# A change to a kernel

A Trainium2 kernel in raw Bass. Each change is traced through the code before it is run; then its result is given, and at the end why.

## The inputs

From the reference program:

~~~python
D_MODEL = 1024
BATCH = 1
SEQ = 1024
DEPTH = 1
HEAD_DIM = 64
N_SB_HEADS = 6
DIL_GROUPS = ((128, 1), (512, 4), (2048, 16))
HG = 2
N_DIL_HEADS = HG * len(DIL_GROUPS)
N_X_HEADS = 4
N_MEM = 256
D_FF = 2816
N_BUCKETS = 32
MAX_DISTANCE = 2048
Q_BLOCK = 128
EPS = 1e-6
N_BRANCH = 3
SB_W = N_SB_HEADS * HEAD_DIM
DIL_W = N_DIL_HEADS * HEAD_DIM
DIL_OUT_W = HG * HEAD_DIM
X_W = N_X_HEADS * HEAD_DIM
IN_COLS = 3 * SB_W + 3 * DIL_W + X_W + N_BRANCH * D_MODEL
kernel_name = "hybrid_gated_stickbreak_dilated_memory_macaron"
_drawn_inputs = setup_inputs
def setup_inputs(seed: int = 0) -> dict:
    key = jax.random.key(seed)
    ks = jax.random.split(key, 24)
    f32 = jnp.float32
    def w(k, shape, fan_in, mult=1.0):
        return jax.random.normal(k, shape, f32) * (mult * fan_in ** -0.5)
    def gain(k, shape):
        return 1.0 + 0.05 * jax.random.normal(k, shape, f32)
    return {
        "x": jax.random.normal(ks[0], (BATCH, SEQ, D_MODEL), f32),
        "mem": jax.random.normal(ks[1], (BATCH, N_MEM, D_MODEL), f32),
        "rel_bias": 0.2 * jax.random.normal(ks[2], (N_BUCKETS, N_DIL_HEADS), f32),
        "ffn1_norm": gain(ks[3], (DEPTH, D_MODEL)),
        "ffn1_w_gu": w(ks[4], (DEPTH, D_MODEL, 2 * D_FF), D_MODEL),
        "ffn1_w_down": w(ks[5], (DEPTH, D_FF, D_MODEL), D_FF),
        "mix_norm": gain(ks[6], (DEPTH, D_MODEL)),
        "mem_norm": gain(ks[7], (DEPTH, D_MODEL)),
        "w_in": w(ks[8], (DEPTH, D_MODEL, IN_COLS), D_MODEL),
        "w_mem_kv": w(ks[9], (DEPTH, D_MODEL, 2 * X_W), D_MODEL),
        "dil_q_gain": gain(ks[10], (DEPTH, HEAD_DIM)),
        "dil_k_gain": gain(ks[11], (DEPTH, HEAD_DIM)),
        "x_q_gain": gain(ks[12], (DEPTH, HEAD_DIM)),
        "x_k_gain": gain(ks[13], (DEPTH, HEAD_DIM)),
        "w_br_sb": w(ks[14], (DEPTH, SB_W, D_MODEL), SB_W),
        "w_br_dil": w(ks[15], (DEPTH, DIL_OUT_W, D_MODEL), DIL_OUT_W),
        "w_br_x": w(ks[16], (DEPTH, X_W, D_MODEL), X_W),
        "w_out": w(ks[17], (DEPTH, D_MODEL, D_MODEL), D_MODEL),
        "ffn2_norm": gain(ks[18], (DEPTH, D_MODEL)),
        "ffn2_w_gu": w(ks[19], (DEPTH, D_MODEL, 2 * D_FF), D_MODEL),
        "ffn2_w_down": w(ks[20], (DEPTH, D_FF, D_MODEL), D_FF),
    }
def setup_inputs(seed=0):
    import zlib
    import numpy as np
    out = dict(_drawn_inputs(seed))
    spreads = {}
    factors = {'rel_bias': 26.037,
     'ffn1_norm': 2.728,
     'mem_norm': 8.0,
     'dil_q_gain': 8.0,
     'dil_k_gain': 8.0,
     'x_q_gain': 8.0,
     'x_k_gain': 8.0,
     'ffn2_norm': 3.089}
    for name, (base, spread) in spreads.items():
        noise = np.random.default_rng([zlib.crc32(name.encode()), seed]).standard_normal(out[name].shape)
        drawn = base * np.exp(spread * noise) if base else spread * noise
        out[name] = jnp.asarray(drawn.astype(out[name].dtype))
    for name, factor in factors.items():
        out[name] = (out[name] * factor).astype(out[name].dtype)
    return out
~~~

## The kernel

This version passes the check below. Parts that the changes do not touch are left out, as marked.

~~~python
from contextlib import ExitStack
import numpy as np
import concourse.bass as bass
from concourse import mybir
P = 128
D = 1024
S = 1024
DT = D // P
FF = 2816
FT = FF // P
MEM = 256
MB = MEM // P
HD = 64
HS, HDL, HX = 6, 6, 4
NG = 3
EPS = 1e-6
NEG = -1e30
GT = 2
NGRP = FT // GT
NRAW, NW = 2, 4
AHEAD = 2
BODY = 6 * GT
U_MEM = 0
U_FFN1 = U_MEM + 4
FFN_UNITS = 3 * FT
U_SB = U_FFN1 + FFN_UNITS
U_DIL = U_SB + 9
U_QX = U_DIL + 9
U_MERGE = U_QX + 2
U_OUT = U_MERGE + 4 * DT
U_FFN2 = U_OUT + DT
UNITS = U_FFN2 + FFN_UNITS
BR = (HS * HD + 2 * HD + HX * HD) // P
BR_OF = ((0, 3), (3, 4), (4, 6))
STRIP = 15 * P
G2_AT, G0_AT, G1_AT = 0, 8 * P, 10 * P
DIL = ((128, 1), (512, 4), (2048, 16))
TOE = 1152
F32 = mybir.dt.float32
F32R = mybir.dt.float32r
ALU = mybir.AluOpType
ACT = mybir.ActivationFunctionType
AX = mybir.AxisListType
PROJ = [("norm", MEM), ("norm", MEM), ("turn", MEM), ("turn", MEM)]
PROJ += [("copy", S), ("copy", S), ("turn", S)] * 3
PROJ += [("norm", S)] * 6 + [("turn", S)] * 3 + [("norm", S)] * 2
PR_SB, PR_DIL, PR_QX = 4, 13, 22
def count_before(kinds, n):
    return sum(k in kinds for k, _ in PROJ[:n])
def bank_pieces(lo, hi):
    return [(a, b) for a, b in ((lo, min(hi, 512)), (max(lo, 512), hi)) if a < b]
def layer(nc, x, mem, weights, gains, head_gains, rel_bias, consts, onehot, out):
    ctx = ExitStack()
    with ctx:
        base = -(-nc.sbuf_base // 64) * 64
        def at(name, off, shape, dt=F32):
            return nc.alloc_sbuf_tensor_at(name, shape, dt, offset=base + off)
        def sem(name):
            return ctx.enter_context(nc.semaphore(name))
        K = 1024
        XT = 0
        HH, HL = 32 * K, 64 * K
        RAW = 96 * K
        WH, WL = RAW + 4 * K * NRAW, RAW + 4 * K * (NRAW + NW)
        MISC = WL + 4 * K * NW
        AR = MISC + 10 * K
# ... lines 67 to 137 left out
        ps = ctx.enter_context(nc.psum_tensor("ps", [P, 4, 1024], F32))
        x_keep = nc.dram_tensor("x_keep", (P, DT * S), F32, kind="Internal").ap()
        toe_keep = nc.dram_tensor("toe_keep", (2, P, NG * TOE), F32, kind="Internal").ap()
# ... lines 141 to 154 left out
        silu_done, glu_done, a_hi_done, a_ready = sem("silu_done"), sem("glu_done"), sem("a_hi_done"), sem("a_ready")
        down_done, down_added = sem("down_done"), sem("down_added")
        pr_copied, pr_sq_done = sem("pr_copied"), sem("pr_sq_done")
        pr_aux, pr_ln, pr_rstd, pr_final = sem("pr_aux"), sem("pr_ln"), sem("pr_rstd"), sem("pr_final")
# ... lines 159 to 164 left out
        xa_z, xa_max, xa_sub, xa_exp, xa_sum, xa_rden, xa_prob = (
            sem(f"xa_{n}") for n in ("z", "max", "sub", "exp", "sum", "rden", "prob"))
        xa_turned, xa_pT, xa_pv, xa_o = (sem(f"xa_{n}") for n in ("turned", "pT", "pv", "o"))
        o_hi_done, o_split = sem("o_hi_done"), sem("o_split")
# ... lines 169 to 172 left out
        y_turned, y_ready, y_out = sem("y_turned"), [sem("y_ready0"), sem("y_ready1")], [sem("y_out0"), sem("y_out1")]
        def after(eng, s, value):
            if not isinstance(value, int) or value > 0:
                eng.wait_ge(s, value)
        def at_turn(k, i, step=BODY):
            return k if i is None else step * i + k
        def o_tile(i):
            return o_sb[:, i, :] if i < 3 else o_dil[:, :] if i == 3 else o_x[:, i - 4, :]
        def merged_tile(m):
            return merged[:, m, :] if m < 6 else merged2[:, m - 6, :]
        def v_dil(g):
            return d_v[:, g] if g < 2 else d_v2
        def proj_dest(n):
            if n < 2:
                return mkT[:, n, :]
            if n < 4:
                return mv[:, :, (n - 2) * P:(n - 1) * P]
            if n < PR_DIL:
                return (sb_q[:, :], sb_k[:, :], sb_v[:, :, :])[(n - 4) % 3]
            if n < PR_DIL + 6:
                return d_qk[:, n - PR_DIL, :]
            if n < PR_QX:
                return v_dil(n - PR_DIL - 6)[:, :, :]
            return x_q[:, n - PR_QX, :]
        def proj_gain(n):
            return 3 if n < 2 else 0 if n < PR_DIL + 3 else 1 if n < PR_QX else 2
        def sum_count(s):
            head, i = divmod(s, 8)
            return head * 13 + (1 + 2 * i if i < 7 else 13)
        def ps_flat(lo, hi):
            return ps[:, 0:2, :].rearrange("p a b -> p (a b)")[:, lo:hi]
        def d_chunks(n):
            return sum(-(-len(dilated_plan(i % 8)[1]) // 4) for i in range(n))
# ... lines 206 to 244 left out
        def _(act):
            def split_hi(k, i=None):
                if i is None and k >= UNITS:
                    return
                act.wait_ge(raw_in[k % NRAW], 16 * (at_turn(k // NRAW, i, BODY // NRAW) + 1))
                after(act, unit_done, at_turn(k, i) - NW + 1)
                nc.scalar.activation(w_hi[:, k % NW].rearrange("p a b -> p (a b)"), raw[:, k % NRAW, :],
                                     ACT.Copy).then_inc(hi_done, 1)
            def square(r, k):
                sq, acc, rB, hf = norm_bufs[r // 2]
                if k > 2:
                    act.wait_ge(acc_done, 7 * r + k - 2)
                nc.scalar.activation(sq[:, k % 2, :] if k else acc[:], xT[:, k, :], ACT.Square).then_inc(sq_done, 1)
            def norm(r):
                sq, acc, rB, hf = norm_bufs[r // 2]
                act.wait_ge(ss_done, r + 1)
                nc.scalar.activation(rB[:], ps[:, 0, :], ACT.Ln, bias=eps_d[:, 0:1]).then_inc(ln_done, 1)
                act.wait_ge(ln_done, r + 1)
                nc.scalar.activation(rB[:], rB[:], ACT.Exp, scale=-0.5).then_inc(rstd_done, 1)
                for k in range(DT):
                    act.wait_ge(hf_done, 8 * r + k + 1)
                    nc.scalar.activation(h_hi[:, k, :], hf[:, k % 2, :], ACT.Copy).then_inc(h_hi_done, 1)
            def ffn_tile(k, t, i=None):
                split_hi(k + AHEAD, i)
                act.wait_ge(unit_done, at_turn(k, i) + 1)
                after(act, glu_done, at_turn(t, i, 2 * GT) - 1)
                nc.scalar.activation(silu[:, t % 2, :], ps[:, 0, :], ACT.Silu).then_inc(silu_done, 1)
                split_hi(k + 1 + AHEAD, i)
# ... lines 273 to 285 left out
            def proj(n, u):
                split_hi(u + AHEAD)
                kind, w = PROJ[n]
                if kind == "norm":
                    i = count_before(("norm",), n)
                    act.wait_ge(pr_copied, n + 1)
                    if i:
                        act.wait_ge(pr_aux, count_before(("norm", "turn"), n))
                    nc.scalar.activation(pr_sq[:, 0:w], proj_dest(n), ACT.Square).then_inc(pr_sq_done, 1)
            def proj_aux(n):
                kind, w = PROJ[n]
                if kind == "norm":
                    i, a = count_before(("norm",), n), count_before(("norm", "turn"), n)
                    act.wait_ge(pr_aux, a + 1)
                    after(act, pr_final, a)
                    nc.scalar.activation(pr_rs[:, 0:w], ps[:, 3, 0:w], ACT.Ln, bias=eps_h[:, 0:1]).then_inc(pr_ln, 1)
                    act.wait_ge(pr_ln, i + 1)
                    nc.scalar.activation(pr_rs[:, 0:w], pr_rs[:, 0:w], ACT.Exp, scale=-0.5).then_inc(pr_rstd, 1)
            def projections(n0, n1, u0):
                for n in range(n0, n1):
                    proj(n, u0 + n - n0)
                    if n > n0:
                        proj_aux(n - 1)
                proj_aux(n1 - 1)
# ... lines 310 to 334 left out
            for k in range(DT):
                act.wait_ge(down_added, DT * (NGRP - 1) + k + 1)
                square(1, k)
            norm(1)
            act.wait_ge(h_ready, 16)
            act.dma_start(x_keep[:, :], xT[:, :, :].rearrange("p k s -> p (k s)")).then_inc(x_kept, 16)
            def sb_explog(s):
                a = (7 - s % 8) * P
                act.wait_ge(sb_z, s + 1)
                after(act, sb_sp_ready, s - 1)
                nc.scalar.activation(sb_l[:, s % 2, a:], ps[:, s % 2, a:], ACT.Abs).then_inc(sb_abs, 1)
                act.wait_ge(sb_abs, s + 1)
                nc.scalar.activation(sb_l[:, s % 2, a:], sb_l[:, s % 2, a:], ACT.Exp, scale=-1.0).then_inc(sb_exp, 1)
                act.wait_ge(sb_exp, s + 1)
                nc.scalar.activation(sb_l[:, s % 2, a:], sb_l[:, s % 2, a:], ACT.Ln, bias=1.0).then_inc(sb_ln, 1)
            def sb_weights(s):
                a = (7 - s % 8) * P
                act.wait_ge(sb_cum, s + 1)
                after(act, sb_av, s - 1)
                nc.scalar.activation(sb_a[:, s % 2, a:], ps[:, s % 2, a:], ACT.Exp).then_inc(sb_a_ready, 1)
            for pair in range(3):
# ... lines 356 to 369 left out
            for n in range(16):
# ... lines 371 to 378 left out
                for c in range(-(-len(blocks) // 4)):
                    w = min(4, len(blocks) - 4 * c) * P
                    act.wait_ge(d_turned, chunks + 1)
                    after(act, d_pv, chunks - 1)
                    nc.scalar.activation(d_pT[:, chunks % 2, 0:w], ps[:, 2, (chunks % 2) * 512:(chunks % 2) * 512 + w],
                                         ACT.Copy).then_inc(d_pT_ready, 1)
# ... lines 385 to 397 left out
            for m in range(DT):
                u = U_MERGE + 4 * m
                for b in range(3):
                    split_hi(u + b + AHEAD)
                    act.wait_ge(unit_done, u + b + 1)
                    if b:
                        after(act, gated_sum, 2 * (m - 1) + b)
                    else:
                        after(act, gated, 3 * (m - 1) + 1)
                    nc.scalar.activation(gate[:, b, :], ps[:, b, :], ACT.Sigmoid).then_inc(gate_done, 1)
                split_hi(u + 3 + AHEAD)
# ... lines 409 to 418 left out
            for b in range(0, 8, 2):
                act.wait_ge(y_turned, b + 1)
                after(act, y_out[0], 16 * (b // 2))
                nc.scalar.activation(y_nat[:, 0, :], ps[:, 0, :], ACT.Copy).then_inc(y_ready[0], 1)
        def d_out(dve, n):
            hh, b = divmod(n, 8)
            dve.wait_ge(d_pv, d_chunks(n + 1))
            nc.vector.tensor_copy(o_dil[hh * HD:hh * HD + HD, b * P:(b + 1) * P],
                                  ps[hh * HD:hh * HD + HD, 3, (n % 2) * 512:(n % 2) * 512 + P]).then_inc(d_o, 1)
        @block.vector
        def _(dve):
            def split_lo(k, i=None):
                if i is None and k >= UNITS:
                    return
                dve.wait_ge(hi_done, at_turn(k, i) + 1)
                nc.vector.tensor_tensor(w_lo[:, k % NW].rearrange("p a b -> p (a b)"), raw[:, k % NRAW, :],
                                        w_hi[:, k % NW].rearrange("p a b -> p (a b)").bitcast(F32),
                                        ALU.subtract).then_inc(split_done, 1)
            def square_sum(r, k):
                sq, acc, rB, hf = norm_bufs[r // 2]
                dve.wait_ge(sq_done, 8 * r + k + 1)
                if k > 1:
                    dve.wait_ge(acc_done, 7 * r + k - 1)
                nc.vector.tensor_tensor(acc[:], acc[:], sq[:, k % 2, :], ALU.add).then_inc(acc_done, 1)
# ... lines 443 to 455 left out
            def glu_tile(k, t, slot, i=None):
                split_lo(k - 1 + AHEAD, i)
                split_lo(k + AHEAD, i)
                count = at_turn(t, i, 2 * GT)
                dve.wait_ge(unit_done, at_turn(k, i) + 1)
                dve.wait_ge(silu_done, count + 1)
                after(dve, a_ready, count - 1)
                nc.vector.scalar_tensor_tensor(out=glu[:, t % 2, :], in0=silu[:, t % 2, :], scalar=0.5, in1=ps[:, 1, :],
                                               op0=ALU.mult, op1=ALU.mult).then_inc(glu_done, 1)
# ... lines 465 to 469 left out
            def add_down(g, k, i=None, finish=None):
                for m in range(DT):
                    if m < DT - 1:
                        dve.wait_ge(down_done, at_turn((DT - 1) * g + m + 1, i, 2 * (DT - 1)))
                    else:
                        dve.wait_ge(unit_done, at_turn(k + 1, i))
                    nc.vector.tensor_tensor(xT[:, m, :], xT[:, m, :], ps[:, 2 + m % 2, :], ALU.add).then_inc(down_added, 1)
                    if finish:
                        finish(m)
# ... lines 479 to 493 left out
            def proj(n, u):
                split_lo(u + AHEAD)
                kind, w = PROJ[n]
                dve.wait_ge(unit_done, u + 1)
                if kind == "turn":
                    after(dve, pr_aux, count_before(("norm", "turn"), n))
                    nc.vector.tensor_copy(pr_vT[:, 0:w], ps[:, n % 2, 0:w]).then_inc(pr_copied, 1)
                elif kind == "copy" and (n - PR_SB) % 3 == 0:
                    nc.vector.tensor_scalar(proj_dest(n), ps[:, n % 2, :], HD ** -0.5, None, ALU.mult).then_inc(pr_copied, 1)
                else:
                    nc.vector.tensor_copy(proj_dest(n), ps[:, n % 2, 0:w]).then_inc(pr_copied, 1)
            def proj_aux(n):
                kind, w = PROJ[n]
                i, a = count_before(("norm",), n), count_before(("norm", "turn"), n)
                if kind == "norm":
                    dve.wait_ge(pr_rstd, i + 1)
                    c = proj_gain(n)
                    nc.vector.scalar_tensor_tensor(out=proj_dest(n), in0=proj_dest(n), scalar=hg[:, c:c + 1],
                                                   in1=pr_rs[:, 0:w], op0=ALU.mult, op1=ALU.mult).then_inc(pr_final, 1)
                elif kind == "turn":
                    dve.wait_ge(pr_aux, a + 1)
                    nc.vector.tensor_copy(proj_dest(n), ps[:, 2, 0:w].rearrange("p (b c) -> p b c", c=P)).then_inc(pr_final, 1)
            def projections(n0, n1, u0):
                for n in range(n0, n1):
                    proj(n, u0 + n - n0)
                    if n > n0:
                        proj_aux(n - 1)
                proj_aux(n1 - 1)
            nc.vector.memset(eps_d[:], D * EPS).then_inc(consts_ready, 1)
            nc.vector.memset(eps_h[:], HD * EPS).then_inc(consts_ready, 1)
            nc.vector.memset(rel[32:33, :], NEG).then_inc(consts_ready, 1)
            dve.wait_ge(gain_in, 16)
            nc.vector.tensor_scalar(g32[:], g_raw[:], float(D) ** 0.5, None, ALU.mult).then_inc(gains_ready, 1)
            dve.wait_ge(hgain_in, 16)
            nc.vector.tensor_scalar(hg[:, 0:1], hg_raw[:, 0:1], 1.0, None, ALU.mult).then_inc(gains_ready, 1)
            nc.vector.tensor_scalar(hg[:, 1:2], hg_raw[:, 1:2], 8.0, None, ALU.mult).then_inc(gains_ready, 1)
            nc.vector.tensor_scalar(hg[:, 2:3], hg_raw[:, 2:3], 1.0, None, ALU.mult).then_inc(gains_ready, 1)
            nc.vector.tensor_scalar(hg[:, 3:4], hg_raw[:, 3:4], 8.0, None, ALU.mult).then_inc(gains_ready, 1)
            dve.wait_ge(gains_ready, 5)
            dve.wait_ge(m_rs_done, 2)
            for b in range(MB):
                nc.vector.tensor_scalar(m_nat[:, b, :], m_nat[:, b, :], m_rs[:, b:b + 1], None, ALU.mult).then_inc(m_scaled, 1)
            for q in range(NG):
                dve.wait_ge(toe_done, q + 1)
                nc.vector.tensor_copy(toe[:, q * TOE:q * TOE + 1024], ps[0:2, q, :]).then_inc(toe_kept, 1)
            nc.vector.tensor_copy(toe[:, :].rearrange("p (g n) -> p g n", g=NG)[:, :, 1024:TOE],
                                  ps[0:2, 3, 0:NG * P].rearrange("p (g n) -> p g n", g=NG)).then_inc(toe_kept, 1)
            for k in range(DT):
                dve.wait_ge(m_turned, k // 4 + 1)
                nc.vector.tensor_scalar(mT[:, k, :], ps[:, k // 4, (k % 4) * MEM:(k % 4 + 1) * MEM],
                                        g32[:, 3, k:k + 1], None, ALU.mult).then_inc(mT_done, 1)
            for k in range(DT):
                dve.wait_ge(mT_hi_done, k + 1)
                nc.vector.tensor_tensor(mT_lo[:, k, :], mT[:, k, :], mT_hi[:, k, :].bitcast(F32),
                                        ALU.subtract).then_inc(mT_split, 1)
            split_lo(0)
            split_lo(1)
            projections(0, 4, U_MEM)
            for b in range(8):
                dve.wait_ge(x_turned, b + 1)
                nc.vector.tensor_copy(xT[:, :, b * P:(b + 1) * P], ps[:, b % 2, :].rearrange("p (k s) -> p k s", s=P)
                                      ).then_inc(xT_done, 1)
            for k in range(1, DT):
                square_sum(0, k)
            norm_rest(0, 0)
            dve.wait_ge(toe_out, 32)
            ffn(0, U_FFN1, lambda m: square_sum(1, m - 1) if m > 1 else None)
            square_sum(1, DT - 1)
            norm_rest(1, 1)
            def sb_softplus(s):
                a = (7 - s % 8) * P
                dve.wait_ge(sb_ln, s + 1)
                if s >= 2:
                    dve.wait_ge(sb_cum, s - 1)
                    dve.wait_ge(sb_sum_ready, sum_count(s - 2))
                nc.vector.scalar_tensor_tensor(out=sb_sp[:, s % 2, a:], in0=ps[:, s % 2, a:], scalar=0.0,
                                               in1=sb_l[:, s % 2, a:], op0=ALU.max, op1=ALU.add).then_inc(sb_soft, 1)
                dve.wait_ge(sb_soft, s + 1)
                nc.vector.tensor_tensor(sb_sp[:, s % 2, a:a + P], sb_sp[:, s % 2, a:a + P], causal,
                                        ALU.mult).then_inc(sb_sp_ready, 1)
            def sb_out(head):
                r = (head % 2) * HD
                dve.wait_ge(sb_av, 8 * head + 8)
                nc.vector.tensor_copy(o_sb[r:r + HD, head // 2, :], ps[r:r + HD, 2, :]).then_inc(sb_o, 1)
            for pair in range(3):
                if pair == 0:
                    dve.wait_ge(x_kept, 16)
                projections(PR_SB + 3 * pair, PR_SB + 3 * pair + 3, U_SB + 3 * pair)
                s0 = 16 * pair
                for s in range(s0, s0 + 16):
                    sb_softplus(s)
                    if s == s0 + 8:
                        sb_out(2 * pair)
                sb_out(2 * pair + 1)
            projections(PR_DIL, PR_QX, U_DIL)
            dve.wait_ge(bias_in, 16 * 2 * 7)
            gap_done = 0
            for n in range(16):
                hh, b = divmod(n, 8)
                segs, blocks = dilated_plan(b)
                lo, hi = segs[0][0], segs[-1][1]
                dve.wait_ge(d_z, n + 1)
                if n > 1:
                    dve.wait_ge(d_turned, d_chunks(n - 1))
                if n:
                    dve.wait_ge(d_exp, n)
                if len(segs) == 1:
                    nc.vector.tensor_tensor_reduce(d_p[:, n % 2, lo:hi], ps_flat(lo, hi), bias[:, hh, lo:hi], 1.0, -3e38,
                                                   ALU.add, ALU.max, b_max[:, 0:1]).then_inc(d_biased, 1)
                else:
                    for c, d in segs:
                        nc.vector.tensor_tensor(d_p[:, n % 2, c:d], ps_flat(c, d), bias[:, hh, c:d], ALU.add).then_inc(d_gap, 1)
                    nc.vector.memset(d_p[:, n % 2, segs[0][1]:segs[1][0]], NEG).then_inc(d_gap, 1)
                    gap_done += 3
                    dve.wait_ge(d_gap, gap_done)
                    nc.vector.tensor_reduce(b_max[:, 0:1], d_p[:, n % 2, lo:hi], AX.X, ALU.max).then_inc(d_biased, 1)
                dve.wait_ge(d_biased, n + 1)
                nc.vector.tensor_scalar(b_nmax[:], b_max[:], -1.0, None, ALU.mult).then_inc(d_negmax, 1)
                dve.wait_ge(d_exp, n + 1)
                after(dve, d_prob, n)
                nc.vector.reciprocal(b_rden[:], b_den[:]).then_inc(d_rden, 1)
                dve.wait_ge(d_rden, n + 1)
                nc.vector.tensor_scalar(d_p[:, n % 2, lo:hi], d_p[:, n % 2, lo:hi], b_rden[:, 0:1], None,
                                        ALU.mult).then_inc(d_prob, 1)
                if n:
                    d_out(dve, n - 1)
            d_out(dve, 15)
            projections(PR_QX, PR_QX + 2, U_QX)
            for n in range(8):
                h, half = divmod(n, 2)
                r = (h % 2) * HD
                z = ps[:, 0, :].rearrange("p (b m) -> p b m", b=4)
                dve.wait_ge(xa_z, n + 1)
                after(dve, xa_prob, n)
                nc.vector.tensor_reduce(x_max[:], z, AX.X, ALU.max).then_inc(xa_max, 1)
                dve.wait_ge(xa_max, n + 1)
                if n:
                    dve.wait_ge(xa_turned, 2 * n)
                nc.vector.tensor_tensor(x_p[:], z, x_max[:].unsqueeze(2).to_broadcast([P, 4, MEM]),
                                        ALU.subtract).then_inc(xa_sub, 1)
                dve.wait_ge(xa_exp, n + 1)
                nc.vector.tensor_reduce(x_den[:], x_p[:], AX.X, ALU.add).then_inc(xa_sum, 1)
                dve.wait_ge(xa_sum, n + 1)
                nc.vector.reciprocal(x_rden[:], x_den[:]).then_inc(xa_rden, 1)
                dve.wait_ge(xa_rden, n + 1)
                nc.vector.tensor_tensor(x_p[:], x_p[:], x_rden[:].unsqueeze(2).to_broadcast([P, 4, MEM]),
                                        ALU.mult).then_inc(xa_prob, 1)
                dve.wait_ge(xa_pv, n + 1)
                nc.vector.tensor_copy(o_x[r:r + HD, h // 2, 512 * half:512 * half + 512],
                                      ps[r:r + HD, 2, 0:512]).then_inc(xa_o, 1)
            for i in range(BR):
                dve.wait_ge(o_hi_done, i + 1)
                nc.vector.tensor_tensor(oM_lo[:, i, :], o_tile(i), oM_hi[:, i, :].bitcast(F32),
                                        ALU.subtract).then_inc(o_split, 1)
            for m in range(DT):
                u = U_MERGE + 4 * m
                for q in range(4):
                    split_lo(u + q + AHEAD)
                for b in range(3):
                    pair = (3, 0, 1)[b]
                    dve.wait_ge(gate_done, 3 * m + b + 1)
                    if b < 2:
                        dve.wait_ge(br_done, 2 * m + b + 1)
                    else:
                        dve.wait_ge(unit_done, u + 4)
                    to = merged_tile(m) if b == 0 else gate[:, b, :]
                    nc.vector.tensor_tensor(to, gate[:, b, :], ps[:, pair, :], ALU.mult).then_inc(gated, 1)
                for b in range(1, 3):
                    dve.wait_ge(gated, 3 * m + 3)
                    if b == 2:
                        dve.wait_ge(gated_sum, 2 * m + 1)
                    nc.vector.tensor_tensor(merged_tile(m), merged_tile(m), gate[:, b, :], ALU.add).then_inc(gated_sum, 1)
            for m in range(DT):
                dve.wait_ge(mg_hi_done, m + 1)
                nc.vector.tensor_tensor(h_lo[:, m, :], merged_tile(m), h_hi[:, m, :].bitcast(F32),
                                        ALU.subtract).then_inc(mg_split, 1)
            dve.wait_ge(x_back_in, 16)
            dve.wait_ge(mg_split, DT)
            for m in range(DT):
                split_lo(U_OUT + m + AHEAD)
                dve.wait_ge(unit_done, U_OUT + m + 1)
                nc.vector.tensor_tensor(xT[:, m, :], x_back[:, m, :], ps[:, 2 + m % 2, :], ALU.add).then_inc(x_added, 1)
                if m > 1:
                    square_sum(2, m - 1)
            square_sum(2, DT - 1)
            norm_rest(2, 2)
            ffn(1, U_FFN2)
            for b in range(1, 8, 2):
                dve.wait_ge(y_turned, b + 1)
                after(dve, y_out[1], 16 * (b // 2))
                nc.vector.tensor_copy(y_nat[:, 1, :], ps[:, 1, :]).then_inc(y_ready[1], 1)
        @block.tensor
        def _(pe):
            def mm(o, a, b, start, stop):
                return pe.matmul(o, a, b, start=start, stop=stop, skip_group_check=True)
            def product(pair, slot, hi, lo, width, tiles=DT, w0=0, there=None):
                halves = [(c, min(c + 512, width)) for c in range(0, width, 512)]
                for k in range(tiles):
                    if there:
                        there(k)
                    first, final = k == 0, k == tiles - 1
                    for c, d in halves:
                        mm(ps[:, pair, c:d], w_hi[:, slot, w0 + k, :], hi(k)[:, c:d], first, False)
                        mm(ps[:, pair, c:d], w_hi[:, slot, w0 + k, :], lo(k)[:, c:d], False, False)
                    for c, d in halves:
                        last = mm(ps[:, pair, c:d], w_lo[:, slot, w0 + k, :], hi(k)[:, c:d], False, final)
                return last
            def hh(k):
                return h_hi[:, k, :]
            def hl(k):
                return h_lo[:, k, :]
            def gate_up(k, t, i=None, there=None):
                for part in range(2):
                    pe.wait_ge(split_done, at_turn(k, i) + part + 1)
                    after(pe, (silu_done, glu_done)[part], at_turn(t, i, 2 * GT))
                    product(part, (k + part) % NW, hh, hl, S, there=there if part == 0 else None).then_inc(unit_done, 1)
            def down(g, k, slot, i=None):
                pe.wait_ge(split_done, at_turn(k, i) + GT)
                pe.wait_ge(a_ready, at_turn(GT * g, i, 2 * GT) + GT)
                for m in range(DT):
                    pair = 2 + m % 2
                    after(pe, down_added, at_turn(DT * g, i, 2 * DT) + max(m - 1, 0))
                    for q in range(GT):
                        s = (k + q) % NW
                        for c in (0, 512):
                            mm(ps[:, pair, c:c + 512], w_hi[:, s, m, :], a_hi[:, slot + q, c:c + 512], q == 0, False)
                            mm(ps[:, pair, c:c + 512], w_hi[:, s, m, :], a_lo[:, slot + q, c:c + 512], False, False)
                        for c in (0, 512):
                            last = mm(ps[:, pair, c:c + 512], w_lo[:, s, m, :], a_hi[:, slot + q, c:c + 512], False, q == GT - 1)
                    if m < DT - 1:
                        last.then_inc(down_done, 1)
                    else:
                        last.then_inc(unit_done, GT)
            def ffn(f, u0, r):
                t0, g0, u1 = FT * f, NGRP * f, u0 + 2 * GT
                gate_up(u0, t0, there=lambda k: pe.wait_ge(h_ready, 8 * r + k + 1))
                for q in range(1, GT):
                    gate_up(u0 + 2 * q, t0 + q)
                with pe.Fori(0, (NGRP - 1) // 2) as i:
                    for half in range(2):
                        k = u1 + 3 * GT * half
                        for q in range(GT):
                            gate_up(k + 2 * q, t0 + GT * (1 + half) + q, i)
                        down(g0 + half, k + 2 * GT, GT * half, i)
                down(g0 + NGRP - 1, u0 + FFN_UNITS - GT, 0)
            def norm_sum(r):
                acc = norm_bufs[r // 2][1]
                pe.wait_ge(acc_done, 7 * r + 7)
                for c in (0, 512):
                    last = mm(ps[:, 0, c:c + 512], ones, acc[:, c:c + 512], True, True)
                last.then_inc(ss_done, 1)
            def proj(n, u, hi, lo, there=None):
                kind, w = PROJ[n]
                pe.wait_ge(split_done, u + 1)
                if n >= 2:
                    pe.wait_ge(pr_copied, n - 1)
                product(n % 2, u % NW, hi, lo, w, there=there).then_inc(unit_done, 1)
            def proj_aux(n):
                kind, w = PROJ[n]
                i, a = count_before(("norm",), n), count_before(("norm", "turn"), n)
                if kind == "norm":
                    pe.wait_ge(pr_sq_done, i + 1)
                    after(pe, pr_final, a)
                    for c in range(0, w, 512):
                        d = min(w, c + 512)
                        last = mm(ps[:, 3, c:d], head_ones, pr_sq[:, c:d], True, True)
                    last.then_inc(pr_aux, 1)
                elif kind == "turn":
                    pe.wait_ge(pr_copied, n + 1)
                    after(pe, pr_final, a)
                    for b in range(w // P):
                        last = pe.transpose(ps[:, 2, b * P:(b + 1) * P], pr_vT[:, b * P:(b + 1) * P], ident)
                    last.then_inc(pr_aux, 1)
            def projections(n0, n1, u0, hi, lo, there=None):
                for n in range(n0, n1):
                    proj(n, u0 + n - n0, hi, lo, there if n == n0 else None)
                    if n > n0:
                        proj_aux(n - 1)
                proj_aux(n1 - 1)
            pe.wait_ge(onehot_in, 16)
            pe.wait_ge(rel_in, 16)
            pe.wait_ge(consts_ready, 3)
            for g in range(NG):
                for c in (0, 512):
                    mm(ps[0:2, g, c:c + 512], rel[:, 2 * g:2 * g + 2], oh[:, g * TOE + c:g * TOE + c + 512], True, True)
                last = mm(ps[0:2, 3, g * P:(g + 1) * P], rel[:, 2 * g:2 * g + 2],
                          oh[:, g * TOE + 1024:(g + 1) * TOE], True, True)
                last.then_inc(toe_done, 1)
            pe.wait_ge(toe_kept, NG + 1)
            pe.wait_ge(cst_in, 16)
            pe.wait_ge(m_scaled, MB)
            for k in range(DT):
                for b in range(MB):
                    last = pe.transpose(ps[:, k // 4, (k % 4) * MEM + b * P:(k % 4) * MEM + (b + 1) * P],
                                        m_nat[:, b, k * P:(k + 1) * P], ident)
                if k % 4 == 3:
                    last.then_inc(m_turned, 1)
            pe.wait_ge(mT_done, DT)
            projections(0, 4, U_MEM, lambda k: mT_hi[:, k, :], lambda k: mT_lo[:, k, :],
                        there=lambda k: pe.wait_ge(mT_split, k + 1))
            pe.wait_ge(pr_copied, 4)
            pe.wait_ge(pr_final, 4)
            for b in range(8):
                pe.wait_ge(x_in[b], 16)
                if b >= 2:
                    pe.wait_ge(xT_done, b - 1)
                for k in range(DT):
                    last = pe.transpose(ps[:, b % 2, k * P:(k + 1) * P], x_nat[:, b, k * P:(k + 1) * P], ident)
                last.then_inc(x_turned, 1)
            norm_sum(0)
            ffn(0, U_FFN1, 0)
            norm_sum(1)
            def sb_scores(s):
                head, j = s // 8, 7 - s % 8
                r = (head % 2) * HD
                after(pe, sb_a_ready, s - 1)
                for c, d in bank_pieces(j * P, S):
                    last = mm(ps[:, s % 2, c:d], sb_k[r:r + HD, j * P:(j + 1) * P], sb_q[r:r + HD, c:d], True, False)
                last.then_inc(sb_z, 1)
            def sb_cumulate(s):
                j = 7 - s % 8
                pe.wait_ge(sb_sp_ready, s + 1)
                if j < 7:
                    pe.wait_ge(sb_sum_ready, sum_count(s - 1))
                for c, d in bank_pieces(j * P, S):
                    mm(ps[:, s % 2, c:d], neg_tri, sb_sp[:, s % 2, c:d], False, False)
                for c, d in bank_pieces((j + 1) * P, S):
                    mm(ps[:, s % 2, c:d], neg_ones, sb_sum[:, s % 2, c:d], False, False)
                mm(ps[:, s % 2, j * P:(j + 1) * P], ident, neg_mask, False, True).then_inc(sb_cum, 1)
            def sb_values(s):
                head, j = s // 8, 7 - s % 8
                r = (head % 2) * HD
                pe.wait_ge(sb_a_ready, s + 1)
                if j == 7:
                    after(pe, sb_o, head)
                for c, d in bank_pieces(j * P, S):
                    last = mm(ps[r:r + HD, 2, c:d], sb_v[:, j, r:r + HD], sb_a[:, s % 2, c:d], j == 7 or (j == 3 and c < 512), j == 0)
                last.then_inc(sb_av, 1)
            for pair in range(3):
                there = (lambda k: pe.wait_ge(h_ready, 8 + k + 1)) if pair == 0 else None
                after(pe, sb_o, 2 * pair)
                projections(PR_SB + 3 * pair, PR_SB + 3 * pair + 3, U_SB + 3 * pair, hh, hl, there)
                pe.wait_ge(pr_copied, PR_SB + 3 * pair + 3)
                pe.wait_ge(pr_final, count_before(("norm", "turn"), PR_SB + 3 * pair + 3))
                s0 = 16 * pair
                sb_scores(s0)
                for s in range(s0, s0 + 16):
                    if s + 1 < s0 + 16:
                        sb_scores(s + 1)
                    if s > s0:
                        sb_values(s - 1)
                    sb_cumulate(s)
                sb_values(s0 + 15)
            pe.wait_ge(sb_o, 6)
            projections(PR_DIL, PR_QX, U_DIL, hh, hl)
            pe.wait_ge(pr_copied, PR_QX)
            pe.wait_ge(pr_final, count_before(("norm", "turn"), PR_QX))
            def d_scores(n):
                head, b = divmod(n, 8)
                r = head * HD
                after(pe, d_biased, n)
                q = lambda g: d_qk[r:r + HD, g, b * P:(b + 1) * P]
                kk = lambda g, c, d: d_qk[r:r + HD, 3 + g, c:d]
                a = (7 - b) * P
                for c, d in bank_pieces(a, 1024):
                    mm(ps_flat(c, d), q(2), kk(2, c - a, d - a), True, True)
                lo = max(b - 1, 0)
                mm(ps_flat(G0_AT + (lo - b + 1) * P, G0_AT + 2 * P), q(0), kk(0, lo * P, (b + 1) * P), True, True)
                for i in range(min(b, 4) + 1):
                    last = mm(ps_flat(G1_AT + i * P, G1_AT + (i + 1) * P), q(1), kk(1, (b - i) * P, (b - i + 1) * P), True, True)
                last.then_inc(d_z, 1)
            def d_values(n):
                head, b = divmod(n, 8)
                r = head * HD
                blocks = dilated_plan(b)[1]
                chunk0 = d_chunks(n)
                nch = -(-len(blocks) // 4)
                pe.wait_ge(d_prob, n + 1)
                for c in range(nch + 1):
                    if c < nch:
                        ch = chunk0 + c
                        after(pe, d_pT_ready, ch - 1)
                        for i, (at_, _, _) in enumerate(blocks[4 * c:4 * c + 4]):
                            col = (ch % 2) * 512 + i * P
                            last = pe.transpose(ps[:, 2, col:col + P], d_p[:, n % 2, at_:at_ + P], ident)
                        last.then_inc(d_turned, 1)
                    if c:
                        ch = chunk0 + c - 1
                        pe.wait_ge(d_pT_ready, ch + 1)
                        if c == 1:
                            after(pe, d_o, n - 1)
                        for i, (_, g, kb) in enumerate(blocks[4 * c - 4:4 * c]):
                            last = mm(ps[r:r + HD, 3, (n % 2) * 512:(n % 2) * 512 + P], v_dil(g)[:, kb, r:r + HD],
                                      d_pT[:, ch % 2, i * P:(i + 1) * P], c == 1 and i == 0, 4 * c - 4 + i == len(blocks) - 1)
                        last.then_inc(d_pv, 1)
            d_scores(0)
            for n in range(16):
                if n + 1 < 16:
                    d_scores(n + 1)
                d_values(n)
            pe.wait_ge(d_o, 16)
            projections(PR_QX, PR_QX + 2, U_QX, hh, hl)
            pe.wait_ge(pr_copied, PR_QX + 2)
            pe.wait_ge(pr_final, count_before(("norm", "turn"), PR_QX + 2))
            for n in range(8):
                h, half = divmod(n, 2)
                r = (h % 2) * HD
                after(pe, xa_sub, n)
                for b in range(4):
                    q0 = (4 * half + b) * P
                    last = mm(ps[:, 0, b * MEM:(b + 1) * MEM], x_q[r:r + HD, h // 2, q0:q0 + P], mkT[r:r + HD, h // 2, :], True, True)
                last.then_inc(xa_z, 1)
                pe.wait_ge(xa_prob, n + 1)
                after(pe, xa_pT, 2 * n)
                for mb in range(MB):
                    for b in range(4):
                        last = pe.transpose(ps[:, 1, mb * 512 + b * P:mb * 512 + (b + 1) * P], x_p[:, b, mb * P:(mb + 1) * P], ident)
                    last.then_inc(xa_turned, 1)
                after(pe, xa_o, n)
                for mb in range(MB):
                    pe.wait_ge(xa_pT, 2 * n + mb + 1)
                    last = mm(ps[r:r + HD, 2, 0:512], mv[:, mb, h * HD:(h + 1) * HD], x_pT[:, mb, :], mb == 0, mb == MB - 1)
                last.then_inc(xa_pv, 1)
            pe.wait_ge(xa_o, 8)
            for m in range(DT):
# ... lines 919 to 929 left out
                for b in range(3):
                    if b == 0:
                        after(pe, gated, 3 * (m - 1) + 1)
                    else:
                        pe.wait_ge(gate_done, 3 * m + b)
# ... lines 935 to 945 left out
            ffn(1, U_FFN2, 2)
            pe.wait_ge(down_added, 16 * NGRP)
            for b in range(8):
                after(pe, y_ready[b % 2], b // 2)
                for k in range(DT):
                    last = pe.transpose(ps[:, b % 2, k * P:(k + 1) * P], xT[:, k, b * P:(b + 1) * P], ident)
                last.then_inc(y_turned, 1)
def dilated_plan(b):
    g2 = [((7 - b + k) * P, 2, k) for k in range(b + 1)]
    g0 = [(G0_AT + (k - b + 1) * P, 0, k) for k in range(max(b - 1, 0), b + 1)]
    g1 = [(G1_AT + i * P, 1, b - i) for i in range(min(b, 4) + 1)]
    end = G1_AT + (min(b, 4) + 1) * P
    segs = [((7 - b) * P, end)] if b else [(7 * P, 8 * P), (9 * P, end)]
    return segs, g2 + g0 + g1
def dilated_windows():
    back = TOE - 1 - P
    return ([(2, G2_AT, 8 * P, back - 7 * P), (0, G0_AT, 2 * P, back - P)]
            + [(1, G1_AT + i * P, P, back - i * P) for i in range(5)])
def t5_bucket(dist):
    exact, last, farthest = 16, 31, 2048
    if dist < exact:
        return dist
    f = np.float32
    large = exact + int(f(np.log(f(dist) / f(exact))) / f(np.log(farthest / exact)) * f(exact))
    return min(large, last)
def bias_onehot():
    t = np.zeros((33, NG, TOE), np.float32)
    for g, (w, d) in enumerate(DIL):
        for x in range(TOE):
            dist = S - 1 - x
            ok = 0 <= dist <= w and dist % d == 0
            t[t5_bucket(dist) if ok else 32, g, x] = 1.0
    return t.reshape(33, NG * TOE)
def constants():
    i, j = np.arange(P)[:, None], np.arange(P)[None, :]
    one = np.ones((P, P))
    tiles = [i == j, -1.0 * (i >= j), -one, one, i // HD == j // HD, i < j, NEG * (i >= j)]
    return np.ascontiguousarray(np.stack([np.asarray(t, np.float32) for t in tiles], axis=1))
def column_units(w, tiles):
    n = w.shape[0] // P
    return [w[:, c * P:(c + 1) * P].reshape(n, P, P).transpose(1, 0, 2).reshape(P, n * P) for c in tiles]
def swiglu_units(w_gu, w_down):
    def gu(g):
        return column_units(w_gu, [c for t in range(GT * g, GT * g + GT) for c in (t, FT + t)])
    def down(g):
        return [w_down[f * P:(f + 1) * P] for f in range(GT * g, GT * g + GT)]
    units = gu(0)
    for g in range(1, NGRP):
        units += gu(g) + down(g - 1)
    return units + down(NGRP - 1)
def weight_units(w_mem_kv, f1_gu, f1_down, w_in, w_br, w_out, f2_gu, f2_down):
    units = column_units(w_mem_kv, range(4)) + swiglu_units(f1_gu, f1_down)
    units += column_units(w_in, [q + 3 * i for q in range(3) for i in range(3)])
    units += column_units(w_in, range(9, 20))
    for m in range(DT):
        units += column_units(w_in, [20 + b * DT + m for b in range(3)])
        units += [np.pad(column_units(w_br, [m])[0], ((0, 0), (0, (DT - BR) * P)))]
    units += column_units(w_out, range(DT)) + swiglu_units(f2_gu, f2_down)
    return np.ascontiguousarray(np.stack(units))
_ORDER = ["x", "mem", "weights", "gains", "head_gains", "rel_bias", "consts", "onehot"]
def kernel(**inputs):
# ... lines 1007 to 1010 left out
    arrays = {
# ... lines 1012 to 1016 left out
        "head_gains": np.stack([np.tile(a[n][0], 2) for n in ("dil_q_gain", "dil_k_gain", "x_q_gain", "x_k_gain")], axis=1),
# ... lines 1018 to 1023 left out
    args = [nc.dram_tensor(f"in_{n}", arrays[f"in_{n}"].shape, F32, kind="ExternalInput").ap() for n in _ORDER]
    out = nc.dram_tensor("out_0", (S, D), F32, kind="ExternalOutput").ap()
# ... lines 1026 to 1029 left out
~~~

## The check

Each version is built for the chip and then run in the instruction-level simulator with its race detector on. The run must end, and the outputs must be finite and agree with the reference within bounds. A version can fail by a data race, a semaphore race, a deadlock, NaN or inf, wrong values, a read of memory that it has not written, or a refusal by the build. The simulator fills memory that was never written with NaN and refuses most reads of bytes that still belong to an earlier tile.

## Change 1, to the kernel above

~~~diff
--- before.py
+++ after.py
@@ -712,7 +712,8 @@
                 pe.wait_ge(a_ready, at_turn(GT * g, i, 2 * GT) + GT)
                 for m in range(DT):
                     pair = 2 + m % 2
-                    after(pe, down_added, at_turn(DT * g, i, 2 * DT) + max(m - 1, 0))
+                    if m >= 2 or i is None:
+                        pe.wait_ge(down_added, at_turn(DT * g, i, 2 * DT) + m - 1)
                     for q in range(GT):
                         s = (k + q) % NW
                         for c in (0, 512):
~~~

### Trace

1. There is one hunk, in `down` on the tensor engine. The old call waited on `down_added` for every `m`, for base + `max(m - 1, 0)`. The new code waits for base + m - 1, and only if `m >= 2 or i is None`. It guards `ps[:, 2 + m % 2, :]`: pair 2 for even m, pair 3 for odd m, two banks each. No buffer, shape or index changes.

2. Values. For m = 2..7 the old and new values agree, base + 1 to base + 6. In the loop m = 0 and m = 1 no longer wait; both had waited for base. In the peeled call (`i` None, g = 10 or 21) m = 0 waits for 8g - 1 = 79 or 175 instead of 80 or 176, and m = 1 waits for 80 or 176 as before. Every value is a positive integer, so the bare `wait_ge` is a legal form.

3. Need. Group g, m = 0 overwrites pair 2, last read by the add of group g-1, m = 6. That add makes `down_added` 8(g-1) + 7 = 8g - 1. For m = 1, pair 3 is freed by the add m = 7, count 8g. The peeled waits for 79 and 80 match these exactly.

4. Is the loop unprotected? After down(g-1), the tensor engine has seen only 8(g-1) + 6, which covers adds 0..5. Adds 6 and 7 need another chain. Between down(g-1) and down(g) lies `gate_up` of group g+1. Its second tile, t = 2(g+1) + 1, waits before part 1 with `after(pe, (silu_done, glu_done)[part], ...)`, so `glu_done` must reach t. That increment is the glu of the first tile of group g+1, on the vector engine.

5. Does that glu follow adds 6 and 7? The vector `ffn` body and part of `glu_tile` are left out. The printed lines still bound the order. `glu_tile` waits for `unit_done` of its own gate/up products, issued after down(g-1) has ended. Down(g-1) at m = 7 waits for `down_added` 8(g-1) + 6. If the vector queue held that glu ahead of those adds, the passing kernel would deadlock. `add_down` is one contiguous loop over m, so adds 6 and 7 also precede the glu.

6. Is queue position enough? The Trainium skill's TensorE page gives VectorE as strict FIFO, and its VectorE page says the next op does not start until the pipe empties, though one that is not held starts earlier. It also warns that this does not make a same-engine read-after-write safe. Here the concern is an old PSUM read against a write by another engine, which starts only after a later vector instruction has completed and raised its semaphore. The reads by adds 6 and 7 are finished by then.

7. Trips by hand, FFN1. At i = 0, half 0, g = 0, the old wait was for 0; no earlier down exists, and memory-projection readers of pairs 2 and 3 were covered by `pe.wait_ge(pr_final, 4)`. At half 1, g = 1, gate_up of tile 5 waits for `glu_done` 5, past adds 1..8. At i = 2, g = 4, tile 11 needs `glu_done` 11, past adds through 32. At i = 4, half 1, g = 9, tile 21 needs `glu_done` 21, past adds through 72. Down(10) then follows down(9) with no gate_up between, and this call keeps its waits.

8. FFN2 start, g = 11. The old wait for 88 was already met by FFN1, so it gave no protection for the output projection. Those `x_added` reads of pairs 2 and 3 precede the sums and norm behind `h_ready`, which the first gate_up awaits; `norm_rest` is left out.

9. Did the removed wait also order the residual? Add(g, 0) reads `xT[:, 0, :]` written by add(g-1, 0), with no vector wait on `down_added`. The tensor engine saw 8(g-1) + 6 before its `down_done` for group g, so slices 0..5 are covered, 0 and 1 among them. Slices 6 and 7 are covered by the kept waits for 8g + 5 and 8g + 6.

10. Could counts deadlock or be met wrongly? Waits only became fewer or lower. `down_added` has one incrementing engine, in order, and `down_done` still rises by seven per group. Add 7 still waits on `unit_done`, and the kept m = 2 wait needs only add 0 of its own group, whose product has been issued.

11. The forecast is a pass. The riskiest access is the m = 0 write of pair 2 in the loop against add m = 6 of the preceding group. The `glu_done` wait in the intervening second `gate_up` closes it, given the inferred vector order. The residual risk is a data race, if the detector does not credit a later vector completion with the earlier reads.

Verdict before the run: it passes the check (chance of passing: 86 in 100).

### Result

The version passed the check.

## Why change 1 passed

A near version failed with a data race:

~~~text
PsumBankConflict: PSUM bank conflict (core 0): DVE READ(ps) and the earlier PE WRITE(ps) both use PSUM bank 4, partitions 0-31, and nothing orders them: the earlier instruction is PE instruction #3272 and engine DVE is only synchronized with PE instructions through #3253.
Prior Instruction I-4704 :  PE Matmult out=[dt.float32@ps_set+2048:[[4096, 128], [1, 512]]] in=[dt.float32r@a_hi_82_set+1024:[[4096, 128], [1, 512]], dt.float32r@w_hi_53_set+1024:[[4096, 128], [1, 128]]] start_tensor_calc=False stop_tensor_calc=False tile_size=(128, 128) tile_position=(0, 0) 
[cut]
~~~

From that version to this one:

~~~diff
--- before.py
+++ after.py
@@ -713,5 +713,5 @@
                 for m in range(DT):
                     pair = 2 + m % 2
-                    if m >= 2:
+                    if m >= 2 or i is None:
                         pe.wait_ge(down_added, at_turn(DT * g, i, 2 * DT) + m - 1)
                     for q in range(GT):
~~~

The fragile place is `down` overwriting pairs 2 and 3 while `add_down` may still be reading them.

In the loop, the second `gate_up` tile of group g+1 lies between down(g-1) and down(g). Its `(silu_done, glu_done)[part]` wait needs a glu that the vector engine completes after all eight adds of group g-1. The loop can therefore drop the waits at m = 0 and 1.

The last call, `down(g0 + NGRP - 1, u0 + FFN_UNITS - GT, 0)`, has no `gate_up` before it. There `i is None` keeps the waits for 79 and 80 in FFN1.

The near version has only `if m >= 2:`. Its message names a write at ps offset 2048 (pair 2, bank 4), with `a_hi` slot 1 and `w_hi` slot 1, m = 0. FFN1's last call gives unit 68 + 1, slot 1; FFN2's gives slot 3. From the last matmul of down(9), m = 6, twelve for m = 7 and six for q = 0 come first, so the first q = 1 matmul is number 19: 3253 + 19 = 3272. The DVE reader is thus likely add m = 6 of group 9.

The deciding rule comes from the message: accesses by two engines to one PSUM bank and the same partitions must be ordered. The Trainium skill's PSUM page agrees.

On a chip. No chip run of this version is shown, and a pass in the simulator leaves that open.

The trace in hindsight. The forecast was right. Steps 4, 5 and 7 decided it: the `glu_done` wait protects the loop, and the last call keeps its own waits.

Step 2 is false in "79 or 175 instead of 80 or 176" and "80 or 176 as before": for g = 21, `DT * g` is 168, so m = 0 waits for 167 instead of 168 and m = 1 waits for 168. The FFN1 values 79 and 80 are right, and the finding stands.

Step 5 inferred the vector order around left-out parts of `ffn` and `glu_tile`; step 8 leaned on hidden `norm_rest`. The pass settles step 11's doubt for the checker: it accepts the `glu_done` chain as ordering the earlier reads.

To carry over. When a PSUM reuse wait is dropped inside a loop because an intervening phase implies it, check the peeled last call separately: where that phase is missing, something else must order the write after the bank's last reader, as the explicit wait at that reader's count does here.
